# A change to a kernel

A Trainium2 kernel in raw Bass. Each change is traced through the code before it is run; then its result is given, and at the end why.

## The inputs

From the reference program:

~~~python
D_MODEL = 2048
BATCH = 1
SEQ = 512
DEPTH = 1
CTX_LEN = 256
GRID_W = 64
D_MIX = D_MODEL
D_GDN = D_MIX // 2
D_RWKV = D_MIX - D_GDN
GDN_HEAD = 128
GDN_HEADS = D_GDN // GDN_HEAD
RWKV_HEAD = 64
RWKV_HEADS = D_RWKV // RWKV_HEAD
CONV_K = 5
CHUNK = 64
LORA_W = 96
LORA_A = 96
EPS = 1e-6
GN_EPS = 64e-5
GDN_COLS = 4 * D_GDN + 4 * GDN_HEADS
RWKV_SHIFT_COLS = 3 * D_RWKV + 2 * LORA_W + 2 * LORA_A
RWKV_COLS = RWKV_SHIFT_COLS + D_RWKV
IN_COLS = GDN_COLS + RWKV_COLS
_first_inputs = first_inputs
_narrow_inputs = first_inputs
D_MIX_2 = D_MODEL
HEAD_DIM = 64
D_ATTN = D_MIX_2 // 2
D_CONV = D_MIX_2 - D_ATTN
N_Q_HEADS = D_ATTN // HEAD_DIM
N_KV_HEADS = 4
GQA_GROUP = N_Q_HEADS // N_KV_HEADS
D_KV = N_KV_HEADS * HEAD_DIM
WINDOW = 128
BLOCK = 128
CONV_WIDTH = 31
CONV_GROUPS = D_CONV // HEAD_DIM
N_BUCKETS = 32
MAX_DISTANCE = 128
LN_EPS = 1e-5
ALPHA = (2.0 * DEPTH) ** 0.25
BETA = (8.0 * DEPTH) ** -0.25
D_IN = sum(SPLIT_SIZES)
_first_inputs_2 = second_inputs
def setup_inputs(seed=0):
    out = dict(first_inputs(seed))
    for name, value in second_inputs(seed + 1).items():
        if name != "x":
            out[name + "_2"] = value
    return out
def setup_inputs(seed=0):
    import zlib
    import numpy as np
    out = dict(_drawn_inputs(seed))
    spreads = {}
    factors = {'sinks_2': 2.88, 'conv_b_2': 8.0}
    for name, (base, spread) in spreads.items():
        noise = np.random.default_rng([zlib.crc32(name.encode()), seed]).standard_normal(out[name].shape)
        drawn = base * np.exp(spread * noise) if base else spread * noise
        out[name] = jnp.asarray(drawn.astype(out[name].dtype))
    for name, factor in factors.items():
        out[name] = (out[name] * factor).astype(out[name].dtype)
    return out
~~~

## The kernel

This version passes the check below. Parts that the changes do not touch are left out, as marked.

~~~python
import math
from contextlib import ExitStack
import concourse.bass as bass
from concourse import mybir
F32 = mybir.dt.float32
F32R = mybir.dt.float32r
ALU = mybir.AluOpType
ACT = mybir.ActivationFunctionType
AX_X = mybir.AxisListType.X
P = 128
D = 2048
KT = D // P
LAT, CTX = 512, 256
TOK = LAT + CTX
GH = 8
PAIRS = 8
# ... lines 17 to 20 left out
UN = 6
# ... lines 22 to 37 left out
def program(nc, io, out):
    ctx = ExitStack()
    with ctx:
        def sb(name, shape, dtype=F32, scope=ctx):
            return scope.enter_context(nc.sbuf_tensor(name, shape, dtype))
        def pb(name, shape):
            return ctx.enter_context(nc.psum_tensor(name, shape, F32))
        def sem(name):
            return ctx.enter_context(nc.semaphore(name))
# ... lines 47 to 57 left out
        first, work = ctx.enter_context(ExitStack()), ctx.enter_context(ExitStack())
        hT = mixers.enter_context(nc.sbuf_tensor("hT", [P, KT, TOK], F32, side="right"))
        ring = sb("ring", [P, RING, HK, P], scope=first)
        arena = sb("arena", [P, io["arena"]], scope=first)
# ... lines 62 to 83 left out
        ydram = nc.dram_tensor("ydram", [16, P, LAT], F32, kind="Internal").ap()
# ... lines 85 to 87 left out
        at = [0]
        def carve(*shape):
            n = 1
            for s in shape:
                n *= s
            v = env["arena"][:, at[0]:at[0] + n]
            at[0] += n
            assert at[0] <= env["arena"].shape[1], at[0]
            if len(shape) == 1:
                return v
            names = "abcd"[:len(shape)]
            return v.rearrange("p (" + " ".join(names) + ") -> p " + " ".join(names),
                               **{k: s for k, s in zip(names[1:], shape[1:])})
        S = {}
# ... lines 102 to 108 left out
        rk_d = nc.dram_tensor("rk_d", [PAIRS, 2, 3, P, 2, UN, 64], F32, kind="Internal").ap()
        rx_d = nc.dram_tensor("rx_d", [PAIRS, 2, P, 2, UN, 64], F32, kind="Internal").ap()
        rv_d = nc.dram_tensor("rv_d", [PAIRS, 2, P, 2, UN, 64], F32, kind="Internal").ap()
        re_d = nc.dram_tensor("re_d", [PAIRS, 2, P, 2, UN], F32, kind="Internal").ap()
        rb_d = nc.dram_tensor("rb_d", [PAIRS, P, LAT], F32, kind="Internal").ap()
        rz_d = nc.dram_tensor("rz_d", [PAIRS, P, LAT], F32, kind="Internal").ap()
# ... lines 115 to 122 left out
                env["arena"] = sb("arena_b", [P, GATES], scope=gates_work)
# ... lines 124 to 129 left out
                env["arena"] = sb("arena_p", [P, WORK], scope=halves_of_h)
            if prefixes == "rg":
                halves_of_h.close()
                env["arena"] = sb("arena_r", [P, CORE], scope=work)
# ... lines 134 to 140 left out
                env["arena"] = sb("arena2", [P, io["arena"] - KT * LAT - 4 * HK * P])
# ... lines 142 to 148 left out
    io, hT, par, cst, gate, mod2, carve, pr = (e[k] for k in ("io", "hT", "par", "cst", "gate", "mod2", "carve", "pr"))
    S, pj, xu, tp8, ones, ident, rows = (e[k] for k in ("S", "pj", "xu", "tp8", "ones", "ident", "rows"))
# ... lines 151 to 285 left out
def phase_gates(nc, e):
    io, hT, carve, S, pj, rows = (e[k] for k in ("io", "hT", "carve", "S", "pj", "rows"))
# ... lines 288 to 307 left out
    with nc.Block() as block:
# ... lines 309 to 356 left out
        def _(dve):
# ... lines 358 to 383 left out
            for d in range(2):
                first = 15 if d else 0
# ... lines 386 to 428 left out
def delta_core(nc, e, free):
    io, S, xu, tp, pjl, pjc, ident, ones, lmask, incl, pr = (
        e[k] for k in ("io", "S", "xu", "tp", "pjl", "pjc", "ident", "ones", "lmask", "incl", "pr"))
# ... lines 432 to 437 left out
        at, view = [0], free[name]
        def carve(*shape):
            n = 1
            for s in shape:
                n *= s
            at[0] += n
            assert at[0] <= view.shape[1], (name, at[0], view.shape[1])
            return shaped(view[:, at[0] - n:at[0]], *shape) if len(shape) > 1 else view[:, at[0] - n:at[0]]
        return carve
    soon, carve, last = carver("soon"), carver("then"), carver("last")
    A = soon(3 * TOK + LAT)
    k_a, KB, q_a = A[:, 0:TOK], shaped(A[:, TOK:3 * TOK], 2, TOK), A[:, 3 * TOK:3 * TOK + LAT]
    G = shaped(free["G"], 2, TOK)
    ET = shaped(free["ET"], 2, UN, P)
# ... lines 452 to 455 left out
    T = carve(2, UN, P)
# ... lines 457 to 459 left out
    KL = [carve(2, UN, P) for _ in range(2)]
# ... lines 461 to 473 left out
    NT, NX = 8, 6
    def size(l):
        return 8 << l
    def delta_sync(sp):
        def load_a(a):
            if a:
                sp.wait_ge(S["g_mt"], a)
                sp.wait_ge(S["g_d"], a)
            sp.dma_start(A, ga_d[a]).then_inc(S["g_la"], 16)
            for d in range(2):
                sp.dma_start(G[:, d, 0:LAT], gate_rows[0, d, a, 0:LAT].partition_broadcast(P)).then_inc(S["g_lg"], 16)
                sp.dma_start(G[:, d, LAT:TOK], gate_rows[0, d, a, GC:GT].partition_broadcast(P)).then_inc(S["g_lg"], 16)
# ... lines 486 to 697 left out
    def delta_vector(dve):
# ... lines 699 to 703 left out
        def start(a, n):
# ... lines 705 to 717 left out
            elif n == 1:
                dve.wait_ge(S["g_e"], 2 * a + 2)
                for d in range(2):
                    dve.wait_ge(S["g_lt"], 2 * a + d + 1)
                    dve.tensor_tensor(LT[a % 2][:, d], tp[:, d], ET[:, d], ALU.mult).then_inc(S["g_ltc"], 1)
            elif n == 2:
# ... lines 724 to 727 left out
                for d in range(2):
                    dve.tensor_tensor(MT[a % 3][:, d], tp[:, 0, 0:4], ET[:, d, 0:4], ALU.mult).then_inc(S["g_mtc"], 1)
# ... lines 730 to 738 left out
        def invert(b, n):
# ... lines 740 to 758 left out
            elif n in (G_VALUES, G_KEYS):
                w = n - G_VALUES
                dve.wait_ge(S["g_vk"], 2 * b + w + 1)
                for d in range(2):
                    dst, c = (KL[b % 2][:, d], tail[b % 3][:, d]) if w else (bV[b % 2][:, d], gc[:, b, 2 + d])
                    dve.tensor_tensor(dst, tp[:, w], c.unsqueeze(2).to_broadcast([P, UN, P]), ALU.mult).then_inc(S["g_vkc"], 1)
# ... lines 765 to 817 left out
        def rest(heads_out):
# ... lines 819 to 825 left out
            dve.wait_ge(S["r_st"], 1 + 16 * PAIRS)
# ... lines 827 to 837 left out
def stream(sp, e, src, half, tiles, start=0):
# ... lines 839 to 845 left out
def split_weights(pool, e, done, loaded, first, halves_n):
    S, ring, w_loaded, w_used = (e[k] for k in ("S", "ring", "w_loaded", "w_used"))
    hi, lo = e["parts"]
    one = e["ones"][:, 0:1].to_broadcast([P, HK * P])
    with pool.Fori(0, halves_n // RING) as i:
        for s in range(RING):
# ... lines 852 to 854 left out
            pool.wait_ge(S[done], DONE + first + i * RING + s - 1)
            pool.tensor_tensor(h, w, one, ALU.mult).then_inc(S[done + "h"], 1)
            pool.wait_ge(S[done + "h"], first + i * RING + s + 1)
            pool.tensor_tensor(l, w, h.bitcast(F32), ALU.subtract).then_inc(w_used, 1)
def column_tile(pe, e, done, lat, ready, each=None):
    S, high, low, w_used = (e[k] for k in ("S", "high", "low", "w_used"))
    w_high, w_low = e["parts"]
    for hf in range(2):
# ... lines 863 to 869 left out
            ah, al = high[:, kk], low[:, kk]
            pe.matmul(lat, wh[:, c], ah, start=kk == 0, stop=False)
            pe.matmul(lat, wh[:, c], al, start=False, stop=False)
            last = pe.matmul(lat, wl[:, c], ah, start=False, stop=kk == KT - 1)
# ... lines 874 to 885 stand in the diff
        eng.dma_start(e["lb_d"][:, g].rearrange("u (i j) -> i u j", j=16),
                      LT[s].rearrange("p d u t -> p (d u) t")[:, :, at:at + 16]).then_inc(S[q + "_h1"], 16)
def blocks_in(sp, e, S, q, a, LBr, LB):
    sp.wait_ge(S[q + "_h1"], 128 * a + 128)
    for d, dst in enumerate((LBr[0:48], LB[64:112])):
        sp.dma_start(dst, e["lb_d"][6 * d:6 * d + 6].rearrange("u g c -> (u g) c")).then_inc(S[q + "_h2"], 16)
# ... lines 892 to 906 left out
def begin_blocks(dve, S, q, a, ZB, first):
    if not first:
# ... lines 909 to 935 left out
def half_tile(pe, e, lat, ctxp, s, hf):
    high, low, wh, wl = (e[k] for k in ("high", "low", "wh", "wl"))
    for k in range(HK):
        kk = hf * HK + k
        for n, (w, a) in enumerate(((wh, high), (wh, low), (wl, high))):
            first, final = kk == 0 and n == 0, kk == KT - 1 and n == 2
# ... lines 942 to 945 left out
def split_high(act, e, n):
    S = e["S"]
    act.wait_ge(S[f"p_w{n % 2}"], n // 2 * 16 + 16)
    if n >= RING:
        act.wait_ge(S["p_done"], n - RING + 1)
    act.activation(e["wh"][:, n % RING], e["ring2"][:, n % 2], ACT.Copy).then_inc(S["p_hi"], 1)
def split_low(dve, e, n):
    S = e["S"]
    dve.wait_ge(S["p_hi"], n + 1)
    dve.tensor_tensor(e["wl"][:, n % RING], e["ring2"][:, n % 2], e["wh"][:, n % RING].bitcast(F32), ALU.subtract).then_inc(S["p_split"], 1)
# ... lines 956 to 969 left out
def phase_proj(nc, e):
    io, carve, S, pj, xu, tp8, blk, istk, rst, RP, pr = (
        e[k] for k in ("io", "carve", "S", "pj", "xu", "tp8", "blk", "istk", "rst", "RP", "pr"))
    C, cst, unused = (e[k] for k in ("C", "cst", "unused"))
    rk_d, rx_d, rv_d, re_d, rb_d, rz_d = (e[k] for k in ("rk_d", "rx_d", "rv_d", "re_d", "rb_d", "rz_d"))
# ... lines 975 to 1008 left out
    def streams_stored(engine):
        engine.wait_ge(S["p_out"], 1 + PAIRS * (OUT[0] + OUT[1]))
        engine.wait_ge(S["p_vs"], 1 + PAIRS * 80)
        engine.wait_ge(S["p_bz"], 1 + PAIRS * 16)
        engine.wait_ge(S["p_zs"], 1 + PAIRS * 16)
# ... lines 1014 to 1019 left out
    with nc.Block() as block:
# ... lines 1021 to 1025 left out
        def _(sp):
            def halves_of(t, n0, n1):
                for n in range(n0, n1):
                    src = io["w_lr"][bass.ds(t + n // 2, 1), :, n % 2 * HK:(n % 2 + 1) * HK].rearrange("a p k c -> p (a k) c")
                    if not isinstance(t, int) or t * 2 + n >= 2:
                        sp.wait_ge(S["p_split"], t * 2 + n - 1)
                    sp.dma_start(e["ring2"][:, n % 2], src).then_inc(S[f"p_w{n % 2}"], 16)
            def lora_up(i):
                for d in range(2):
                    src = io["w_lup"][bass.ds(i, 1), :, d * 2 * P:(d + 1) * 2 * P].rearrange("a p c -> p (a c)")
                    sp.dma_start(lw[d][0:LORA].rearrange("p b c -> p (b c)"), src).then_inc(S["p_lw"], 16)
            def store_streams(i, d):
                sp.wait_ge(S["p_x"], i * 2 + d + 1)
                for hh in range(2):
                    for c, n, s0 in r_segs(d, hh):
                        for q, src in enumerate((sg, bb, kd)):
                            sp.dma_start(rk_d[bass.ds(i, 1), hh, q, :, d, s0:s0 + n].rearrange("a p u t -> p (a u) t"),
                                         src[:, 64 * c:64 * (c + n)].rearrange("p (u t) -> p u t", t=64)).then_inc(S["p_out"], 16)
                        sp.dma_start(re_d[bass.ds(i, 1), hh, :, d, s0:s0 + n].rearrange("a p u -> p (a u)"),
                                     eg[:, c:c + n]).then_inc(S["p_out"], 16)
                    c, n, s0 = r_segs(d, hh)[0]
                    n = min(n, r_lat(hh))
                    sp.dma_start(rx_d[bass.ds(i, 1), hh, :, d, s0:s0 + n].rearrange("a p u t -> p (a u) t"),
                                 gi[:, 64 * c:64 * (c + n)].rearrange("p (u t) -> p u t", t=64)).then_inc(S["p_out"], 16)
            def store_values(i):
                sp.wait_ge(S["p_vc"], i * 2 + 2)
# ... lines 1052 to 1141 left out
                    half_tile(pe, e, lats[b][:, 0:LAT], ctxs[b][:, 0:CTX] if ctx else None, 2 * b + hf, hf).then_inc(S["p_done"], 1)
# ... lines 1143 to 1219 left out
        def _(act):
# ... lines 1221 to 1230 left out
            def scaled(h, j):
                src, dst = raws[j], mixed[j]
# ... lines 1233 to 1407 left out
        def _(dve):
# ... lines 1409 to 1433 left out
            def sums(i, d):
                back = slice(None, None, -1 if d else 1)
                dve.wait_ge(S["p_sg"], 1 + i * 4 + 2 * d + 2)
                for n0 in (0, 384):
                    link(dve.tensor_tensor_scan(cs[:, n0:n0 + 384][:, back], rst[d][:, back], sg[:, n0:n0 + 384][:, back], 0.0, ALU.mult, ALU.add))
                dve.tensor_tensor(sg, cs, sg, ALU.subtract).then_inc(S["p_cs"], 1)
            def streams(i, d):
                dve.wait_ge(S["p_ka"], i * 2 + d + 1)
# ... lines 1442 to 1445 left out
                else:
                    dve.wait_ge(S["p_zs"], 1 + i * 16 + 16)
                    link(dve.tensor_copy(kds, kd[:, 0:LAT]))
                dve.wait_ge(S["p_ex"], i * 2 + d + 1)
# ... lines 1450 to 1454 left out
                dve.tensor_tensor(gi[:, 0:LAT], r, gi[:, 0:LAT], ALU.mult).then_inc(S["p_x"], 1)
# ... lines 1456 to 1512 left out
            def period(i):
                m = 16 + 8 * i
                dve.wait_ge(S["p_rt"], i * 2 + 2)
# ... lines 1516 to 1521 left out
                if i == PAIRS - 1:
                    dve.wait_ge(S["p_lo"], 2 * PAIRS)
# ... lines 1524 to 1529 left out
                dve.wait_ge(S["p_x"], i * 2 + 2)
                dve.scalar_tensor_tensor(kds, r, prm(i, R_RK), kds, ALU.mult, ALU.mult).then_inc(S["p_rk"], 1)
# ... lines 1532 to 1536 left out
                dve.wait_ge(S["p_bs"], i + 1)
                dve.tensor_tensor(kds, v[:, 0:LAT], up[0][:, 0:LAT], ALU.mult).then_inc(S["p_bv"], 1)
                dve.wait_ge(S["p_bv"], 1 + i + 1)
# ... lines 1540 to 1548 left out
            dve.memset(eps[:], 1e-6).then_inc(S["p_v0"], 1)
            dve.memset(VX[:], 0.0).then_inc(S["p_v0"], 1)
# ... lines 1551 to 1563 left out
            for j in range(4):
                x = (raw_k, raw_v)[j % 2]
                weights(2 * j + 4)
                dve.wait_ge(S["p_ev"], j + 1)
                link(dve.tensor_scalar(lora[part, j], x[part], lc[part, j, 0:1], None, ALU.mult))
                shift(dve, lora[:, j], x, lc[:, j], 6, part)
                shift(dve, lora[:, j], x, lc[:, j], 4, part).then_inc(S["p_mix"], 1)
# ... lines 1571 to 1576 left out
            mixes(0, 1, "p_kr")
            weights(16)
            mixes(0, 2, "p_mv")
# ... lines 1580 to 1584 left out
            dve.wait_ge(S["p_mix"], 4)
            dve.wait_ge(S["p_split"], 2 * TILES)
OUT_DVE, OUT_ACT, OUT_AT = (0, 2, 4, 9), (0, 2, 4, 11), 7
def phase_rwkv(nc, e):
    io, carve, S, pj, xu, tp8, istk, RP = (
        e[k] for k in ("io", "carve", "S", "pj", "xu", "tp8", "istk", "RP"))
    rk_d, rx_d, rv_d, re_d, rb_d, rz_d, ydram, unused = (
# ... lines 1592 to 1601 stand in the diff
    RX, MB, MC = ([carve(2, NL[hh], 64) for hh in range(2)] for _ in range(3))
    eg = [carve(2, UN) for _ in range(2)]
    Xs = carve(2, UN, 32)
    e["at"][0] = max(e["at"][0], at_set + 19800)
# ... lines 1606 to 1620 left out
    arena = e["arena"]
    free = dict(Z=Z, LBr=LBr, LB=LB, ZBr=ZBr, ZB=ZB, tm=tm, bmask=bmask[:, 0:8], soon=soon, G=G, LT=delta_LT, ET=ET,
                then=arena[:, at_set:at_out], last=arena[:, at_out:at_kept])
    delta_sync, delta_tensor, delta_scalar, delta_vector = delta_core(nc, e, free)
    csk, acc = e["csk"], e["arena"][:, CORE - 16 * 512:].rearrange("p (g c) -> p g c", c=512)
# ... lines 1626 to 1630 left out
    HEADS = (slice(0, 64), slice(64, 128))
    MERGE = 3
    NT, NX = 2 * MERGE, 2 * MERGE - 2
# ... lines 1634 to 1638 left out
    def slot(hh, j, d):
        return r_slots(d, hh).index(chunk(hh, j, d))
    def lmask64(level, d):
        at = 12 + 2 * 2 * 64 + ((level - 4) * 2 + d) * 32
        return bmask[:, at:at + 32]
    def load_set(eng, a, there):
        i, hh = a // 2, a % 2
        eng.dma_start(RX[hh][:].rearrange("p d u t -> p d (u t)"), rx_d[i, hh, :, :, 0:NL[hh]].rearrange("p d u t -> p d (u t)")).then_inc(there, 16)
        eng.dma_start(KX[hh][:].rearrange("p d u t -> p (d u t)"), rk_d[i, hh, 0].rearrange("p d u t -> p (d u t)")).then_inc(there, 16)
        eng.dma_start(V[hh][:].rearrange("p d u t -> p (d u t)"), rv_d[i, hh].rearrange("p d u t -> p (d u t)")).then_inc(there, 16)
        eng.dma_start(eg[hh][:].rearrange("p d u -> p (d u)"), re_d[i, hh].rearrange("p d u -> p (d u)")).then_inc(there, 16)
    def set_there(eng, a):
        if a:
            eng.wait_ge(S["r_lp"], a * SET)
        else:
            eng.wait_ge(S["r_ls"], SET)
# ... lines 1655 to 1658 left out
    with nc.Block() as block:
        @block.gpsimd
        def _(pool):
            for n, name in enumerate(("r_y", "r_st")):
                pool.memset(unused[:, n:n + 1], 0.0).then_inc(S[name], 1)
            for x in range(256):
                if x >= LATE:
                    pool.wait_ge(S["r_lu"], x - LATE + 1)
                pool.dma_start(late[:, x % LATE], io["w_ada"][8 + x // 16, :, x % 16]).then_inc(S[f"r_lw{x % LATE}"], 16)
        @block.sync
# ... lines 1669 to 1677 stand in the diff
                sp.dma_start(z[:], rz_d[i]).then_inc(S["r_lb"], 16)
            def blocks_there(a):
                sp.wait_ge(S["r_pa"], a * 2 + 2)
                blocks_out(sp, e, S, "r", a, LT[a % 2], range(4))
                blocks_in(sp, e, S, "r", a, LBr, LB)
            def blocks_back(a):
                inverse_out(sp, e, S, "r", a, ZBr, ZB)
# ... lines 1685 to 1698 stand in the diff
        @block.tensor
        def _(pe):
            delta_start, delta_rest = delta_tensor(pe)
            def done(last, sem):
                for ins in last:
# ... lines 1704 to 1713 stand in the diff
                if name == "BT":
# ... lines 1715 to 1732 stand in the diff
                                          start=True, stop=True) for hs in HEADS]
# ... lines 1734 to 1741 stand in the diff
                        last = [pe.matmul(o[hs, d, u], T[hs, d, u] if l else TT[a % 2][hs, d, u], istk[hs], start=True, stop=True)
                                for hs in HEADS]
# ... lines 1744 to 1753 stand in the diff
                        last = [pe.matmul(o[hs, d, u], LT[a % 2][hs, d, u], T[hs, d, u], start=True, stop=True) for hs in HEADS]
                    done(last, "r_x")
            def right(a, l):
                o = bank(a, f"right{l}")
                for d in range(2):
                    pe.wait_ge(S["r_xs"], a * NX + (l - 1) * 2 + d + 1)
                    for u in range(UN):
# ... lines 1761 to 1773 stand in the diff
                    right(a, R_RIGHT.index(n) + 1)
            def scan(i, hh, fill):
                m = i * 2 + hh
                O = outs[i % 2]
                for j in range(UN):
                    at = [(d, chunk(hh, j, d), slot(hh, j, d)) for d in range(2)]
                    if j == 0:
                        set_there(pe, m)
                        pe.wait_ge(S["r_tt"], m * NT + NT)
                    for d, c, u in at:
                        for hs in HEADS:
                            pe.matmul(W_[hs, d], LC[hh][hs, d, u], V[hh][hs, d, u], start=d == 0, stop=False, skip_group_check=True)
                    pe.wait_ge(S["r_s"], states_by(m, j))
                    for d, c, u in at:
                        last = [pe.matmul(W_[hs, d], KX[hh][hs, d, u], St[hs, d], start=False, stop=True, skip_group_check=True) for hs in HEADS]
                    done(last, "r_w")
                    for d, c, u in at:
                        for hs in HEADS:
                            pe.matmul(DS_[hs, d], CT[hh][hs, d, u], V[hh][hs, d, u], start=d == 0, stop=False, skip_group_check=True)
                    for d, c, u in at:
                        for hs in HEADS:
                            pe.matmul(DS_[hs, d], istk[hs], St[hs, d], start=False, stop=False, skip_group_check=True)
                    for d, c, u in at:
                        if c < 8:
                            begins = hh == 0 and j == 4 and d == 0
                            if begins and i >= 2:
                                pe.wait_ge(S["r_y"], i)
                            for hs in HEADS:
                                pe.matmul(O[hs, c], RX[hh][hs, d, u], St[hs, d], start=begins, stop=False, skip_group_check=True)
                            for hs in HEADS:
                                pe.matmul(O[hs, c], MC[hh][hs, d, u], V[hh][hs, d, u], start=False, stop=False, skip_group_check=True)
                    fill(3 * j)
                    pe.wait_ge(S["r_wc"], m * 6 + j + 1)
# ... lines 1807 to 1810 left out
                    pe.wait_ge(S["r_sac"], m * 6 + j + 1)
# ... lines 1812 to 1815 left out
                    for d, c, u in at:
                        if c < 8:
                            done([pe.matmul(O[hs, c], MB[hh][hs, d, u], SA[j % 2][hs, d], start=False, stop=True, skip_group_check=True)
                                  for hs in HEADS], "r_o")
                    fill(3 * j + 2)
            def heads_out(i):
                pe.wait_ge(S["r_yx"], i + 1)
                for c in range(8):
                    last = [pe.matmul(outs[i % 2][hs, c], Oc[hs, c], istk[hs], start=True, stop=True) for hs in HEADS]
                done(last, "r_yt")
            def pair(i, more, first=False):
                def fill0(n):
                    prepare(i * 2 + 1, n)
                    if n == OUT_AT and not first:
# ... lines 1830 to 1837 left out
            products(0)
# ... lines 1839 to 1841 left out
            for i in range(1, PAIRS - 1):
                pair(i, True)
            pair(PAIRS - 1, False)
            delta_rest(lambda: heads_out(PAIRS - 1))
# ... lines 1846 to 1868 stand in the diff
                    for d in range(2):
# ... lines 1870 to 1875 stand in the diff
                    act.wait_ge(S["r_w"], m * 12 + 2 * j + 2)
                    if j:
                        act.wait_ge(S["r_sa"], m * 12 + 2 * j)
                    act.activation(W[:], W_, ACT.Copy, scale=-1.0).then_inc(S["r_wc"], 1)
                    if j == 0 and m + 1 < 2 * PAIRS:
                        load_set(act, m + 1, S["r_lp"])
                    for n in range(3 * j, 3 * j + 3):
                        fill(n)
            def heads_out(i, n):
                if n == 0:
                    act.wait_ge(S["r_oc"], i + 1)
                    act.activation(osq[:].rearrange("p c t -> p (c t)"), Oc[:].rearrange("p c t -> p (c t)"), ACT.Square).then_inc(S["r_sq"], 1)
                elif n == 1:
                    act.wait_ge(S["r_vr"], i + 1)
                    act.activation(rstd[:], rstd[:], ACT.Sqrt, bias=eps[:], scale=1.0 / 64).then_inc(S["r_sd"], 1)
                elif n == 2:
                    act.wait_ge(S["r_lb"], i * 32 + 32)
                    act.activation(zs[:], z[:], ACT.Sigmoid).then_inc(S["r_zs"], 1)
                else:
                    act.wait_ge(S["r_y"], 1 + i + 1)
                    act.dma_start(ydram[i + 8], ybuf[:]).then_inc(S["r_st"], 16)
            def pair(i, more, first=False):
                def fill0(n):
                    if n in OUT_ACT and not first:
                        heads_out(i - 1, OUT_ACT.index(n))
# ... lines 1901 to 1917 left out
        def _(dve):
            delta_start, delta_rest = delta_vector(dve)
            n_ = [0]
            def link(ins):
                n_[0] += 1
                ins.then_inc(S["r_v"], 1)
                dve.wait_ge(S["r_v"], n_[0])
            dve.memset(eps[:], 64e-5).then_inc(S["r_v0"], 1)
            dve.memset(LB, 0.0).then_inc(S["r_v0"], 1)
            dve.wait_ge(S["r_v0"], 2)
            dve.wait_ge(S["r_b16"], 16)
            def group(a, name, n):
                hh, o = a % 2, bank(a, name)
                dve.wait_ge(S["r_q"], a * 6 + 2 * n + 2)
                dst, mask, nu = {"LC": (LC, strict64, UN), "MB": (MB, incl64, NL[hh]), "MC": (MC, incl64, NL[hh])}[name]
                dve.tensor_tensor(dst[hh][:], o[:, :, 0:nu], mask.unsqueeze(2).to_broadcast([P, 2, nu, 64]), ALU.mult).then_inc(S["r_pd"], 1)
            def spread(a):
                dve.wait_ge(S["r_h4"], 64 * a + 64)
                dve.tensor_tensor(TT[a % 2][:].rearrange("p d u (b j) -> p (d u) b j", j=16),
                                  Z[:].rearrange("p d u j -> p (d u) j").unsqueeze(2).to_broadcast([P, 2 * UN, 4, 16]),
                                  bmask[:, 8:12].unsqueeze(1).unsqueeze(3).to_broadcast([P, 2 * UN, 4, 16]), ALU.mult).then_inc(S["r_t"], 2)
            def blocks(a, n):
                if n == R_TURNED:
                    begin_blocks(dve, S, "r", a, ZB, a == 0)
                    blocks_turn(dve, S, "r", a, LBr, LB)
                for k in R_STEPS.get(n, ()):
                    step_blocks(dve, S, "r", a, k, LB, ZB, tm)
# ... lines 1945 to 1955 stand in the diff
                    for d in range(2):
                        dve.wait_ge(S["r_x"], a * 2 * NX + (l - 1) * 4 + 2 * d + 2)
                        mk = lmask64(l + 3, d).rearrange("p (n b) -> p n b", b=b).unsqueeze(1).to_broadcast([P, UN, 32 // b, b])
                        dve.tensor_tensor(Xs[:, d].rearrange("p u (n b) -> p u n b", b=b), halves(o[:, d], b, d), mk, ALU.mult).then_inc(S["r_xs"], 1)
                if n in R_RIGHT:
                    l = R_RIGHT.index(n) + 1
                    b, o = 8 << l, bank(a, f"right{l}")
                    for d in range(2):
                        dve.wait_ge(S["r_u"], a * 2 * NX + (l - 1) * 4 + 2 * d + 2)
                        v = halves(T[:, d], b, d)
                        dve.tensor_tensor(v, v, o[:, d, :, 0:32].rearrange("p u (n b) -> p u n b", b=b), ALU.add).then_inc(S["r_t"], 1)
            def later(m, n):
                which = 0 if m < 4 else 2
                at = sum(LATER.get(q, 0) for q in range(n))
                for k in range(at, at + LATER.get(n, 0)):
                    c, a = csk[:, 3 * k + which:3 * k + which + 1], acc[:, m]
                    dve.wait_ge(S[f"r_lw{k % LATE}"], m * (256 // LATE) + k // LATE * 16 + 16)
                    if k == 0:
                        dve.tensor_scalar(a, late[:, k % LATE], c, None, ALU.mult).then_inc(S["r_lu"], 1)
                    else:
                        dve.wait_ge(S["r_lu"], m * 16 + k)
                        dve.scalar_tensor_tensor(a, late[:, k % LATE], c, a, ALU.mult, ALU.add).then_inc(S["r_lu"], 1)
            def scan(i, hh, fill):
                m = i * 2 + hh
                egs = eg[hh][:].rearrange("p d u -> p (d u)")
                for j in range(UN):
# ... lines 1982 to 1986 left out
                    dve.wait_ge(S["r_sa"], m * 12 + 2 * j + 2)
                    dve.tensor_copy(SA[j % 2][:], SA_).then_inc(S["r_sac"], 1)
                    fill(3 * j + 1)
                    later(m, 3 * j + 1)
                    dve.wait_ge(S["r_ds"], m * 12 + 2 * j + 2)
                    dve.tensor_tensor(St[:], DS_, egs[:, u0:u1 + 1:u1 - u0].unsqueeze(2).to_broadcast([P, 2, 64]), ALU.mult).then_inc(S["r_s"], 1)
                    fill(3 * j + 2)
                    later(m, 3 * j + 2)
            def heads_out(i, n):
                O, yT = outs[i % 2], outs[i % 2].rearrange("p c t -> p (c t)")
                if n == 0:
                    dve.wait_ge(S["r_o"], outs_by(2 * i + 1))
# ... lines 1999 to 2001 left out
                    dve.tensor_tensor(Oc[:], O, mean.unsqueeze(2).to_broadcast([P, 8, 64]), ALU.subtract).then_inc(S["r_oc"], 1)
                elif n == 1:
                    dve.wait_ge(S["r_sq"], i + 1)
                    dve.tensor_reduce(rstd[:], osq[:], AX_X, ALU.add).then_inc(S["r_vr"], 1)
                elif n == 2:
                    dve.wait_ge(S["r_sd"], i + 1)
                    link(dve.reciprocal(rstd[:], rstd[:]))
                    dve.tensor_tensor(Oc[:], Oc[:], rstd.unsqueeze(2).to_broadcast([P, 8, 64]), ALU.mult).then_inc(S["r_yx"], 1)
                    dve.wait_ge(S["r_zs"], i + 1)
                    link(dve.tensor_tensor(z[:], z[:], zs[:], ALU.mult))
                else:
                    dve.wait_ge(S["r_yt"], 2 * i + 2)
                    link(dve.scalar_tensor_tensor(bv[:], yT, rp[:, R_GG:R_GG + 1], bv[:], ALU.mult, ALU.add))
                    dve.wait_ge(S["r_st"], 1 + i * 16)
                    dve.scalar_tensor_tensor(ybuf[:], bv[:], rp[:, R_GB:R_GB + 1], z[:], ALU.add, ALU.mult).then_inc(S["r_y"], 1)
            def pair(i, more, first=False):
# ... lines 2018 to 2026 stand in the diff
                def fill1(n):
                    if more:
                        prepare(i * 2 + 2, n)
                        blocks(i * 2 + 3, n)
                    else:
                        delta_start(0, n)
                if i:
                    dve.wait_ge(S["r_s"], i * 13)
                dve.memset(St[:], 0.0).then_inc(S["r_s"], 1)
                scan(i, 0, fill0)
                scan(i, 1, fill1)
            for n in range(18):
# ... lines 2039 to 2044 stand in the diff
            pair(PAIRS - 1, False)
            delta_rest(lambda n: heads_out(PAIRS - 1, n))
def phase_out(nc, e):
    io, carve, S, pj, gate, mod2, pr, ones = (e[k] for k in ("io", "carve", "S", "pj", "gate", "mod2", "pr", "ones"))
# ... lines 2049 to 2171 left out
def phase_two(nc, e):
    io, ring, carve, S, pj, xu, tp8, pr, ones, ident, mod2, out = (
        e[k] for k in ("io", "ring", "carve", "S", "pj", "xu", "tp8", "pr", "ones", "ident", "mod2", "out"))
# ... lines 2175 to 2218 left out
    with nc.Block() as block:
# ... lines 2220 to 2263 left out
        def _(pe):
# ... lines 2265 to 2270 left out
            for i in range(4):
# ... lines 2272 to 2277 left out
                def scores(h):
                    if h >= 2:
                        pe.wait_ge(S["n_at"], i * 2 + h // 2)
                    hs = slice(64 * (h % 2), 64 * (h % 2) + 64)
# ... lines 2282 to 2294 left out
                def values(h):
# ... lines 2296 to 2298 left out
                    hs = slice(64 * (h % 2), 64 * (h % 2) + 64)
# ... lines 2300 to 2379 left out
        def _(act):
# ... lines 2381 to 2404 left out
            for i in range(4):
# ... lines 2406 to 2426 left out
                T = 8 * i
# ... lines 2428 to 2513 left out
        def _(dve):
# ... lines 2515 to 2540 left out
            def unit(u):
# ... lines 2542 to 2659 left out
            norm_rows(KT, X, 8, 2)
PHASES = [(phase_mod, "a"), (phase_gates, "b"), (phase_proj, "pq"), (phase_rwkv, "rg"),
          (phase_out, "o"), (phase_two, "nz")]
SEMS = """a_par a_cst a_rows a_zero a_add a_x a_sig a_sq a_ss a_eps a_rt a_scl a_xn a_h a_hc a_cs a_mc a_d a_used a_row a_turn a_w0 a_w1 a_w2 a_w3 a_w4 a_w5 a_w6 a_w7
# ... lines 2664 to 2670 stand in the diff
def constants():
    import numpy as np
    cols, at, n = [], {}, 0
    def add(name, a):
        nonlocal n
        a = np.asarray(a, np.float32).reshape(P, -1)
        at[name] = n
# ... lines 2678 to 2825 left out
~~~

## The check

Each version is built for the chip and then run in the instruction-level simulator with its race detector on. The run must end, and the outputs must be finite and agree with the reference within bounds. A version can fail by a data race, a semaphore race, a deadlock, NaN or inf, wrong values, a read of memory that it has not written, or a refusal by the build. The simulator fills memory that was never written with NaN and refuses most reads of bytes that still belong to an earlier tile.

## Change 1, to the kernel above

~~~diff
--- before.py
+++ after.py
@@ -874,12 +874,12 @@
         last.then_inc(S[done], 1)
 STEPS = 15
 LATE = 4
-LATER = {0: 1, 1: 2, 5: 2, 6: 1, 7: 2, 8: 2, 9: 2, 10: 1, 11: 1, 17: 2}
-R_STEPS = {12: range(0, 3), 13: range(3, 6), 14: range(6, 9), 15: range(9, 12), 16: range(12, 15)}
-R_BT, R_CT, R_LC, R_MB, R_MC, R_SPREAD, R_NEXT, R_TURNED, R_DONE = 0, 2, 1, 3, 4, 4, 8, 12, 17
-R_TURN, R_LEFT, R_RIGHT = (5, 9, 12), (6, 10), (7, 11)
+LATER = {0: 1, 2: 1, 3: 1, 4: 2, 5: 1, 6: 1, 8: 1, 9: 1, 13: 2, 14: 2, 15: 1, 16: 1, 17: 1}
+R_STEPS = {5: range(0, 2), 6: range(2, 4), 7: range(4, 6), 8: range(6, 8), 9: range(8, 10), 11: range(10, 13), 12: range(13, 15)}
+R_SPREAD, R_BT, R_NEXT, R_LC, R_CT, R_MB, R_MC, R_TURNED, R_DONE = 0, 0, 1, 2, 4, 6, 9, 5, 12
+R_TURN, R_LEFT, R_RIGHT = (1, 7, 11), (3, 8), (5, 10)
 R_ORDER_OF = {name: n for n, name in enumerate(
-    ("BT", "LC", "CT", "MB", "MC", "turn0", "left1", "right1", "next", "turn1", "left2", "right2", "turn2"))}
+    ("BT", "turn0", "next", "LC", "left1", "CT", "right1", "MB", "turn1", "left2", "MC", "right2", "turn2"))}
 def blocks_out(eng, e, S, q, a, LT, of):
     for g in of:
         s, at = slice(16 * g, 16 * g + 16), 16 * g % LT.shape[3]
@@ -1592,10 +1592,10 @@
         e[k] for k in ("rk_d", "rx_d", "rv_d", "re_d", "rb_d", "rz_d", "ydram", "unused"))
     NL = [r_lat(0), r_lat(1)]
     unit = 2 * UN * P
-    soon, G, delta_LT = carve(3 * unit), carve(unit), carve(unit)
-    at_key = e["at"][0]
-    KA, BX, CX, T = (carve(2, UN, 64) for _ in range(4))
-    ET = e["arena"][:, at_key:at_key + unit]
+    KA, BX, CX = ([carve(2, UN, 64) for _ in range(2)] for _ in range(3))
+    soon = e["arena"][:, 0:3 * unit]
+    G, delta_LT, ET = carve(unit), carve(unit), carve(unit)
+    T = carve(2, UN, 64)
     LT = [carve(2, UN, 64) for _ in range(2)]
     at_set = e["at"][0]
     KX, V, BT, CT, LC, TT = ([carve(2, UN, 64) for _ in range(2)] for _ in range(6))
@@ -1669,9 +1669,9 @@
         def _(sp):
             def load_a(a, of=(0, 1, 2)):
                 for q in of:
-                    dst = (KA, BX, CX)[q]
+                    dst = (KA, BX, CX)[q][a % 2]
                     sp.dma_start(dst[:].rearrange("p d u t -> p (d u t)"),
-                                 rk_d[a // 2, a % 2, q].rearrange("p d u t -> p (d u t)")).then_inc(S["r_la"], 16)
+                                 rk_d[a // 2, a % 2, q].rearrange("p d u t -> p (d u t)")).then_inc(S[("r_la", "r_lc")[a % 2]], 16)
             def load_rest(i):
                 sp.wait_ge(S["r_y"], 1 + i)
                 sp.dma_start(bv[:], rb_d[i]).then_inc(S["r_lb"], 16)
@@ -1685,14 +1685,16 @@
                 inverse_in(sp, e, S, "r", a, Z)
             load_a(0, (0, 1))
             sp.dma_start(bmask, io["base16"]).then_inc(S["r_b16"], 16)
+            load_a(1)
             blocks_there(0)
             blocks_back(0)
             for a in range(1, 2 * PAIRS):
+                blocks_there(a)
+                if a + 1 < 2 * PAIRS:
+                    sp.wait_ge(S["r_q"], a * 6)
+                    load_a(a + 1)
                 if a % 2 == 0:
                     load_rest(a // 2 - 1)
-                sp.wait_ge(S["r_q"], a * 6)
-                load_a(a)
-                blocks_there(a)
                 blocks_back(a)
             load_rest(PAIRS - 1)
             delta_sync(sp)
@@ -1704,10 +1706,12 @@
                     ins.then_inc(S[sem], 1)
             def products(a):
                 o = bank(a - 1, "next")
-                pe.wait_ge(S["r_la"], a * 48 + 48)
+                if a:
+                    pe.wait_ge(S["r_pe"], a * 2 - 1)
+                pe.wait_ge(S[("r_la", "r_lc")[a % 2]], a // 2 * 48 + 48)
                 for d in range(2):
                     for u in range(UN):
-                        last = [pe.matmul(o[hs, d, u], BX[hs, d, u], KA[hs, d, u], start=True, stop=True) for hs in HEADS]
+                        last = [pe.matmul(o[hs, d, u], BX[a % 2][hs, d, u], KA[a % 2][hs, d, u], start=True, stop=True) for hs in HEADS]
                     done(last, "r_p")
             def group(a, name):
                 hh, o = a % 2, bank(a, name)
@@ -1715,18 +1719,15 @@
                     if a:
                         pe.wait_ge(S["r_t"], a * NT)
                 elif name == "LC":
-                    if a:
-                        pe.wait_ge(S["r_tt"], a * NT)
-                    else:
-                        pe.wait_ge(S["r_pa"], 2)
+                    pe.wait_ge(S["r_tt"], a * NT + 2)
                 elif name == "CT":
-                    pe.wait_ge(S["r_pe"], a * 2 + 1)
+                    pe.wait_ge(S["r_pd"], a * 3 + 1)
                 elif name == "MB":
-                    pe.wait_ge(S["r_pd"], a * 3 + 1)
+                    pe.wait_ge(S["r_pe"], a * 2 + 2)
                     set_there(pe, a)
                 else:
-                    pe.wait_ge(S["r_pe"], a * 2 + 2)
-                left, right = {"BT": (BX, None), "CT": (CX, None), "LC": (CX, KA), "MB": (BX, RX[hh]), "MC": (CX, RX[hh])}[name]
+                    pe.wait_ge(S["r_tt"], a * NT + 4)
+                left, right = {"BT": (BX[hh], None), "CT": (CX[hh], None), "LC": (CX[hh], KA[hh]), "MB": (BX[hh], RX[hh]), "MC": (CX[hh], RX[hh])}[name]
                 for d in range(2):
                     for u in range(NL[hh] if name in ("MB", "MC") else UN):
                         last = [pe.matmul(o[hs, d, u], left[hs, d, u], istk[hs] if right is None else right[hs, d, u],
@@ -1734,8 +1735,12 @@
                 done(last, "r_p" if right is None else "r_q")
             def turn_back(a, l):
                 o = bank(a, f"turn{l}")
-                if l == 0:
-                    pe.wait_ge(S["r_pd"], a * 3 + 2)
+                if l == 0 and a:
+                    pe.wait_ge(S["r_tt"], a * NT)
+                elif l == 0:
+                    pe.wait_ge(S["r_pa"], 2)
+                elif l == 2:
+                    pe.wait_ge(S["r_pd"], a * 3 + 3)
                 for d in range(2):
                     pe.wait_ge(S["r_t"], a * NT + l * 2 + d + 1)
                     for u in range(UN):
@@ -1744,10 +1749,12 @@
                     done(last, "r_tr")
             def left(a, l):
                 o = bank(a, f"left{l}")
-                if l == 1:
-                    pe.wait_ge(S["r_pd"], a * 3 + 3)
+                if l == 2:
+                    pe.wait_ge(S["r_pd"], a * 3 + 2)
                 elif a + 1 < 2 * PAIRS:
                     pe.wait_ge(S["r_pa"], (a + 1) * 2 + 2)
+                else:
+                    pe.wait_ge(S["r_pe"], a * 2 + 1)
                 for d in range(2):
                     pe.wait_ge(S["r_tt"], a * NT + (l - 1) * 2 + d + 1)
                     for u in range(UN):
@@ -1761,13 +1768,15 @@
                         last = [pe.matmul(o[hs, d, u, 0:32], TT[a % 2][hs, d, u], Xs[hs, d, u], start=True, stop=True) for hs in HEADS]
                     done(last, "r_u")
             def prepare(a, n):
-                for at, name in ((R_BT, "BT"), (R_LC, "LC"), (R_CT, "CT"), (R_MB, "MB"), (R_MC, "MC")):
+                if n == R_BT:
+                    group(a, "BT")
+                if n in R_TURN:
+                    turn_back(a, R_TURN.index(n))
+                if n == R_NEXT and a + 1 < 2 * PAIRS:
+                    products(a + 1)
+                for at, name in ((R_LC, "LC"), (R_CT, "CT"), (R_MB, "MB"), (R_MC, "MC")):
                     if n == at:
                         group(a, name)
-                if n == R_NEXT and a + 1 < 2 * PAIRS:
-                    products(a + 1)
-                if n in R_TURN:
-                    turn_back(a, R_TURN.index(n))
                 if n in R_LEFT:
                     left(a, R_LEFT.index(n) + 1)
                 if n in R_RIGHT:
@@ -1846,23 +1855,21 @@
         @block.scalar
         def _(act):
             delta_start, delta_rest = delta_scalar(act)
-            act.dma_start(CX[:].rearrange("p d u t -> p (d u t)"), rk_d[0, 0, 2].rearrange("p d u t -> p (d u t)")).then_inc(S["r_la"], 16)
+            act.dma_start(CX[0][:].rearrange("p d u t -> p (d u t)"), rk_d[0, 0, 2].rearrange("p d u t -> p (d u t)")).then_inc(S["r_la"], 16)
             load_set(act, 0, S["r_ls"])
             act.wait_ge(S["r_v0"], 2)
             def products(a):
                 o = bank(a - 1, "next")
                 for d in range(2):
-                    act.wait_ge(S["r_p"], a * 8 + 2 * d + 2)
+                    act.wait_ge(S["r_p"], a * 8 + 2 * d if a else 2 * d + 2)
                     act.activation(LT[a % 2][:, d], o[:, d], ACT.Copy).then_inc(S["r_pa"], 1)
                 act.wait_ge(S["r_pa"], a * 2 + 2)
                 blocks_out(act, e, S, "r", a, LT[a % 2], range(4, 8))
             def prepare(a, n):
                 if n in (R_BT, R_CT):
                     dst, name = (BT, "BT") if n == R_BT else (CT, "CT")
-                    act.wait_ge(S["r_p"], a * 8 + (6 if n == R_BT else 8))
+                    act.wait_ge(S["r_p"], a * 8 + (6 if n == R_BT else 12 if a + 1 < 2 * PAIRS else 8))
                     act.activation(dst[a % 2][:], bank(a, name), ACT.Copy).then_inc(S["r_pe"], 1)
-                if n == R_NEXT and a + 1 < 2 * PAIRS:
-                    products(a + 1)
                 if n in R_TURN:
                     l = R_TURN.index(n)
                     o, b = bank(a, f"turn{l}"), 8 << l
@@ -1870,6 +1877,8 @@
                         act.wait_ge(S["r_tr"], a * 2 * NT + l * 4 + 2 * d + 2)
                         t, s = (halves(TT[a % 2][:, d], b, 1 - d), halves(o[:, d], b, 1 - d)) if l else (T[:, d], o[:, d])
                         act.activation(t, s, ACT.Copy).then_inc(S["r_tt"], 1)
+                if n == R_NEXT and a + 1 < 2 * PAIRS:
+                    products(a + 1)
             def scan(i, hh, fill):
                 m = i * 2 + hh
                 for j in range(UN):
@@ -1945,11 +1954,11 @@
                 if n == R_DONE:
                     inverse_turn(dve, S, "r", a, ZBr, ZB)
             def prepare(a, n):
+                if n == R_SPREAD:
+                    spread(a)
                 for q, (at, name) in enumerate(((R_LC, "LC"), (R_MB, "MB"), (R_MC, "MC"))):
                     if n == at:
                         group(a, name, q)
-                if n == R_SPREAD:
-                    spread(a)
                 if n in R_LEFT:
                     l = R_LEFT.index(n) + 1
                     b, o = 8 << l, bank(a, f"left{l}")
@@ -2018,9 +2027,6 @@
                 def fill0(n):
                     if n in OUT_DVE and not first:
                         heads_out(i - 1, OUT_DVE.index(n))
-                    if first and n < 3:
-                        for q in range(R_TURNED + 2 * n, R_TURNED + 2 * n + 2):
-                            blocks(1, q)
                     prepare(i * 2 + 1, n)
                     if more:
                         blocks(i * 2 + 2, n)
@@ -2039,6 +2045,7 @@
                 blocks(0, n)
             for n in range(18):
                 prepare(0, n)
+                blocks(1, n)
             pair(0, True, True)
             for i in range(1, PAIRS - 1):
                 pair(i, True)
@@ -2664,7 +2671,7 @@
 b_h b_l b_z b_w b_out b_scan b_x b_p b_tr b_ea b_y b_v b_gc b_ex b_eg
 g_b16 g_d g_ds g_e g_la g_lc g_lg g_lt g_ltc g_lv g_m g_mt g_mtc g_o g_oo g_rt g_s g_sa g_sac g_sh g_md g_sq g_ss g_st g_t g_tr g_tt g_u g_v g_v0 g_vk g_vkc g_w g_wc g_x g_xs g_y g_z g_h1 g_h2 g_h3 g_h4 g_fl g_fb g_zm
 q_conv q_nc q_nl q_ns q_pre q_ps q_rc q_rows q_rw q_sig q_silu q_sq q_ss q_st q_v0 q_vs q_zs q_zz q_tr
-p_bs p_bv p_bz p_cs p_done p_ev p_ex p_hi p_ka p_kr p_lo p_lw p_mix p_mv p_out p_pre p_rk p_rt p_sg p_split p_sq p_ss p_th p_v p_v0 p_vc p_vs p_vt p_vx p_w0 p_w1 p_x p_zs r_b16 r_ds r_la r_lb r_ls r_lp r_m r_o r_oc r_p r_pa r_pe r_q r_s r_sa r_sac r_sd r_sq r_st r_t r_tr r_tt r_u r_v r_v0 r_vr r_w r_wc r_x r_xs r_y r_yt r_yx r_z r_zero r_zs r_lu r_lw0 r_lw1 r_lw2 r_lw3 r_h1 r_h2 r_h3 r_h4 r_fl r_fb r_zm r_pd
+p_bs p_bv p_bz p_cs p_done p_ev p_ex p_hi p_ka p_kr p_lo p_lw p_mix p_mv p_out p_pre p_rk p_rt p_sg p_split p_sq p_ss p_th p_v p_v0 p_vc p_vs p_vt p_vx p_w0 p_w1 p_x p_zs r_b16 r_ds r_la r_lc r_lb r_ls r_lp r_m r_o r_oc r_p r_pa r_pe r_q r_s r_sa r_sac r_sd r_sq r_st r_t r_tr r_tt r_u r_v r_v0 r_vr r_w r_wc r_x r_xs r_y r_yt r_yx r_z r_zero r_zs r_lu r_lw0 r_lw1 r_lw2 r_lw3 r_h1 r_h2 r_h3 r_h4 r_fl r_fb r_zm r_pd
 o_y0 o_y1 o_y2 o_y3 o_y4 o_y5 o_y6 o_y7 o_w o_x o_xx o_r o_ss o_sq o_v o_rt o_n o_h o_b o_bd o_bm o_done o_doneh o_yh o_yl o_hh o_hl
 n_done n_doneh n_hi n_vt n_ysh n_ysl n_xa n_xs n_pw n_kv n_dup n_ev n_at n_sc n_p n_tr n_pt n_pv n_y n_ks n_cv n_m n_x n_u n_v0 n_v
 z_g z_gm z_xs z_s z_sq z_ss z_u z_y z_r z_c z_rt z_n z_i z_m z_rr z_o z_st""".split()
~~~

### Trace

1. Hunks.
- Constants: a new slot order for the preparation groups, new `LATER`, `R_STEPS` and `R_ORDER_OF`.
- Buffers: `KA`, `BX`, `CX` become two each; `soon` becomes `arena[:, 0:3*unit]`, over them; `ET` gets its own space.
- Sync: `load_a` picks `[a % 2]` and `r_la`/`r_lc`; `blocks_there(a)` moves ahead of the `r_q` wait; `load_a` runs one set further ahead.
- Tensor: new waits in `products`, `group`, `turn_back`, `left`; `prepare` reordered.
- Scalar: new `r_p` targets; `products` after the turns.
- Vector: `spread` first; `blocks(1, n)` moves into the prologue.
- `SEMS`: `r_lc` added.

2. Do the tables still cover everything? `LATER` is 9 up to n=9 and 7 from n=13, total 16, as before. `R_STEPS` covers 2+2+2+2+2+3+2 = 15 steps, equal to `STEPS`. Complete.

3. PSUM slots. `bank` is left out. The old waits (BT on right2, LC on turn2, CT on BT) fit two alternating slots, each group waiting for the one two places back. The new order is BT0, turn0 1, next 2, LC 3, left1 4, CT 5, right1 6, MB 7, turn1 8, left2 9, MC 10, right2 11, turn2 12.
- BT waits `r_t` 6a: right2 of a-1.
- turn0 waits `r_tt` 6a: turn2 of a-1. For a=0 it waits `r_pa` 2, the copy of products(0), whose slot index is -11 and odd like turn0.
- next, as products(a+1), waits `r_pe` 2a+1: BT.
- LC waits `r_tt` 6a+2: turn0. left1 waits `r_pa` 2a+4: next. For a=15 there is no next and it waits `r_pe` 31: BT(15), the last even user.
- CT waits `r_pd` 3a+1: LC. MB waits `r_pe` 2a+2: CT. left2 waits `r_pd` 3a+2: MB. MC waits `r_tt` 6a+4: turn1. turn2 waits `r_pd` 3a+3: MC.
- right1 and right2 reuse the slot of left1 and left2 and wait only `r_xs` per d; turn1 reuses right1's with `r_t` per d. Could d=0 collide with a read of d=1 in one bank? The printed `products` already lets the scalar engine read `o[:, 0]` while PE writes `o[:, 1]`. The PSUM page of the Trainium skill makes simultaneous use of one bank and quadrant by two engines an error, so in the version that passes the two d halves are separated by bank. Two halves of six 64-column blocks fit one bank each.

4. `r_p` counts. `done` gives two increments; products calls it per d (4), BT and CT once each (2). Before BT(a) the count is 8a+4. BT gives 8a+6. products(a+1) gives 8a+8 and 8a+10, which is `a*8 + 2*d` for its own a. CT gives 8a+12, or 128 when a=15, matching the 8a+8 arm. For a=0, products waits 2 and 4. `r_q` still counts LC, MB, MC as 2, 4, 6, in DVE's order. All targets are exact.

5. Operand loads. `r_la` for a=0: 32 from sync plus 16 from scalar is 48. `r_lc` for a=1: 48; for a=3: 96. At iteration a, sync waits `r_q` 6a (MC(a-1) complete) and overwrites set (a+1)%2, whose last reader is MC(a-1). The DMA page warns against two transfers in flight sharing a count; here load a+2 is issued only after products(a) consumed load a. For a=1, load_a(2) waits 6. At a=15 none is issued. No partial completion can meet a wait.

6. `lb_d`, `LB`, `Z`, `LT`. products(a) now starts at n=1 of prepare(a-1); can `blocks_out` of a overwrite `lb_d` while `blocks_in(a-1)` reads? PE's turn0(a-1) waits `r_t` from `spread(a-1)`, and `spread` waits `r_h4` 64(a-1)+64, the end of a-1's chain. products(a) follows turn0 on PE. The same edge protects `Z`. `LT[a%2]` was last read by left2(a-2) on PE and by the finished DMAs of a-2. Sync still has `blocks_back(a-1)` before `blocks_there(a)`, which keeps `LB` safe.

7. Set buffers written earlier than before. `spread` writes `TT[a%2]` at n=0 of scan a-1, whose own set is the other one. Scan a-2's SA matmuls finished before DVE passed its last `r_ds` wait. BT at n=0 on scalar follows `r_w` of the new scan. `T` from turn0 overwrites what turn2(a-1) read, earlier on PE. The scan's wait `r_tt` m*6+6 covers LC, MB, MC and BT, CT because PE passed `r_pd` 3a+3 and `r_pe` 2a+2 beforehand.

8. Deadlock, first trip. DVE's blocks(1,5) needs `blocks_there(1)`, which needs `r_pa` 4 from products(1) at n=1: `r_lc` 48 and `r_pe` 1, both available. It no longer stands behind `r_q` 6. Sync then waits for MC(0) at n=9, and `blocks_back(1)` needs DVE n=12. In pair(1), sync's a=4 `load_rest(1)` waits `r_y` 2, given at DVE n=9, before n=12. Each PE fill waits on DVE or scalar fills of smaller n: left1 (3) on scalar 1, CT (4) on DVE 2, turn2 (11) on DVE 9 and 10. No ring forms.

9. `soon` over `KA`, `BX`, `CX`. Six buffers of 768 are 4608 = 3*1536, assuming the carve offset is 0 at the phase's start (the reset is left out). Delta's `load_a(0)` has no wait in its body and writes `A`, 2816 elements: `KA`, `BX[0]` and part of `BX[1]`. Sync reaches it after `load_rest(7)`, which waits `r_y` 8. That is heads_out(6), issued on DVE at n=9 of prepare(15). DVE evacuated MB(15), the last reader of `BX[1]`, at n=6 after `r_q`; LC(15) read `KA[1]` at n=2. So `A` is ordered. `CX[1]` (3840 to 4608) is read by MC(15) at n=9 and could still be in use; whether sync loads anything there this early is in left-out lines. `ET` and `G` are dedicated.

10. Space before `LT` falls from 10752 to 9984 elements. `r_lc` is listed and starts with its phase like `r_la`.

11. Weighing: every printed count and buffer hand-over agrees. The riskiest new access is delta's first load into `soon`, closed by `sp.wait_ge(S["r_y"], 1 + i)` with i=7 after DVE's MB evacuation. The remaining risk is an unseen early write over `CX[1]`. The forecast is a pass.

Verdict before the run: it passes the check (chance of passing: 80 in 100).

### Result

The version passed the check. It also gave the right result on a Trainium2 chip.

## Why change 1 passed

A near version failed with a semaphore race:

~~~text
SemaphoreRace: PE (I-8764) waits for semaphore $153 r_la >= 48, which can be met by SP (I-8147) (incremented it to 16), Activation (I-19653) (incremented it to 32), SP (I-8148) (incremented it to 48) and also by SP (I-8150) (incremented it to 64), SP (I-8151) (incremented it to 80), SP (I-8152) (incremented it to 96): on hardware the wait may pass after either.
~~~

From that version to this one (the hunks that bear on the fault; one other is left out):

~~~diff
--- before.py
+++ after.py
@@ -1672,5 +1672,5 @@
                     dst = (KA, BX, CX)[q][a % 2]
                     sp.dma_start(dst[:].rearrange("p d u t -> p (d u t)"),
-                                 rk_d[a // 2, a % 2, q].rearrange("p d u t -> p (d u t)")).then_inc(S["r_la"], 16)
+                                 rk_d[a // 2, a % 2, q].rearrange("p d u t -> p (d u t)")).then_inc(S[("r_la", "r_lc")[a % 2]], 16)
             def load_rest(i):
                 sp.wait_ge(S["r_y"], 1 + i)
@@ -1709,5 +1709,5 @@
                 if a:
                     pe.wait_ge(S["r_pe"], a * 2 - 1)
-                pe.wait_ge(S["r_la"], a * 48 + 48)
+                pe.wait_ge(S[("r_la", "r_lc")[a % 2]], a // 2 * 48 + 48)
                 for d in range(2):
                     for u in range(UN):
@@ -2672,5 +2672,5 @@
 g_b16 g_d g_ds g_e g_la g_lc g_lg g_lt g_ltc g_lv g_m g_mt g_mtc g_o g_oo g_rt g_s g_sa g_sac g_sh g_md g_sq g_ss g_st g_t g_tr g_tt g_u g_v g_v0 g_vk g_vkc g_w g_wc g_x g_xs g_y g_z g_h1 g_h2 g_h3 g_h4 g_fl g_fb g_zm
 q_conv q_nc q_nl q_ns q_pre q_ps q_rc q_rows q_rw q_sig q_silu q_sq q_ss q_st q_v0 q_vs q_zs q_zz q_tr
-p_bs p_bv p_bz p_cs p_done p_ev p_ex p_hi p_ka p_kr p_lo p_lw p_mix p_mv p_out p_pre p_rk p_rt p_sg p_split p_sq p_ss p_th p_v p_v0 p_vc p_vs p_vt p_vx p_w0 p_w1 p_x p_zs r_b16 r_ds r_la r_lb r_ls r_lp r_m r_o r_oc r_p r_pa r_pe r_q r_s r_sa r_sac r_sd r_sq r_st r_t r_tr r_tt r_u r_v r_v0 r_vr r_w r_wc r_x r_xs r_y r_yt r_yx r_z r_zero r_zs r_lu r_lw0 r_lw1 r_lw2 r_lw3 r_h1 r_h2 r_h3 r_h4 r_fl r_fb r_zm r_pd
+p_bs p_bv p_bz p_cs p_done p_ev p_ex p_hi p_ka p_kr p_lo p_lw p_mix p_mv p_out p_pre p_rk p_rt p_sg p_split p_sq p_ss p_th p_v p_v0 p_vc p_vs p_vt p_vx p_w0 p_w1 p_x p_zs r_b16 r_ds r_la r_lc r_lb r_ls r_lp r_m r_o r_oc r_p r_pa r_pe r_q r_s r_sa r_sac r_sd r_sq r_st r_t r_tr r_tt r_u r_v r_v0 r_vr r_w r_wc r_x r_xs r_y r_yt r_yx r_z r_zero r_zs r_lu r_lw0 r_lw1 r_lw2 r_lw3 r_h1 r_h2 r_h3 r_h4 r_fl r_fb r_zm r_pd
 o_y0 o_y1 o_y2 o_y3 o_y4 o_y5 o_y6 o_y7 o_w o_x o_xx o_r o_ss o_sq o_v o_rt o_n o_h o_b o_bd o_bm o_done o_doneh o_yh o_yl o_hh o_hl
 n_done n_doneh n_hi n_vt n_ysh n_ysl n_xa n_xs n_pw n_kv n_dup n_ev n_at n_sc n_p n_tr n_pt n_pv n_y n_ks n_cv n_m n_x n_u n_v0 n_v
~~~

The easiest break is the new early load. `load_a(1)` now follows `load_a(0, (0, 1))` with no wait on set 0, so up to six transfers are in flight: three of set 0 (one of them from the scalar queue) and three of set 1.

The rule is on the DMA page of the Trainium skill and in the message: completions of transfers in flight together may mix, so a shared count short of their total does not say which landed. The near version counted all six on `r_la`. PE's wait for 48 was meant for 16 + 16 + 16 of set 0, but SP's next three increments, to 64, 80 and 96, could also meet it. `products(0)` could then read `BX[0]` or `KA[0]` before their data landed.

Here `S[("r_la", "r_lc")[a % 2]]` in `load_a` and in `products` separates the parities, with the target `a // 2 * 48 + 48`. Within one parity, `load_a(a + 1)` follows `sp.wait_ge(S["r_q"], a * 6)`. That value means `MC` of set a-1 has finished, and PE issued it after passing the load wait of set a-1. So no second load of a parity is in flight at its wait.

The old kernel used one semaphore safely because each `load_a(a)` after set 0's stood behind that `r_q` wait.

The trace in hindsight. The forecast was right. Step 5 decided it: 32 + 16 = 48 on `r_la`, 48 then 96 on `r_lc`, and no later load of the same parity before its predecessor is consumed. It did not spell out that sets 0 and 1 start together, which is the near version's fault; step 11 ranked the `soon` overlay as riskier instead.

Step 3 rested on the left-out `bank` and inferred the bank split of the d halves from the passing code. Step 9 assumed a carve offset of 0 and left the early use of `CX[1]` to unseen lines. The simulator pass shows no race or bank conflict reported there; the chip run shows a right result, not the absence of every race.

To carry over. When a load is moved ahead so that two buffer sets are in flight together and one set is waited for alone, check that each set counts on its own semaphore, and that the next load on that semaphore is issued only after the previous one's wait has passed or after all the increments which that wait counts have arrived.
